# A change to a kernel

A Trainium2 kernel in Tile. Each change is traced through the code before it is run; then its result is given, and at the end why.

## The inputs

From the reference program:

~~~python
D_MODEL = 1024
BATCH = 1
SEQ = 512
DEPTH = 2
DEC_BATCH = 8
DEC_SEQ = 16
PAST_LEN = 256
CHUNK = 64
HEAD_DIM = 64
H_A = 8
H_B = 8
H_C = 8
H_D = 8
D_A = H_A * HEAD_DIM
D_B = H_B * HEAD_DIM
D_C = H_C * HEAD_DIM
D_D = H_D * HEAD_DIM
RWKV_W_LORA = 64
RWKV_A_LORA = 64
RWKV_G_LORA = 128
A_COLS = 3 * D_A + RWKV_W_LORA + RWKV_A_LORA + RWKV_G_LORA
B_COLS = 3 * D_B + H_B
AB_COLS = A_COLS + B_COLS
C_COLS = 3 * D_C
D_COLS = 4 * D_D
CD_COLS = C_COLS + D_COLS
FOX_Q_BLOCK = 128
BAND_CHUNKS = 8
BAND = BAND_CHUNKS * CHUNK
REL_CLIP = 128
D_FF = 2816
CONV_W = 3
N_AB = (DEPTH + 1) // 2
N_CD = DEPTH // 2
RMS_EPS = 1e-6
GN_EPS = 64e-5
ATTN_SCALE = HEAD_DIM ** -0.5
kernel_name = 'hybrid_streaming_encoder_step'
STATE_NAMES = ('fox_k', 'fox_v', 'fox_logf', 'rwkv', 'rwkv_shift', 'chunk_k', 'chunk_v', 'hgrn', 'ffn_conv')
~~~

The reference program's inputs, by name, type and shape:

~~~text
x_prompt: float32 [1, 512, 1024]
x_sample: float32 [8, 16, 1024]
c_prompt: float32 [1, 1024]
c_sample: float32 [8, 1024]
cache_fox_k: float32 [1, 8, 256, 8, 64]
cache_fox_v: float32 [1, 8, 256, 8, 64]
cache_fox_logf: float32 [1, 8, 256, 8]
state_rwkv: float32 [1, 8, 8, 64, 64]
state_rwkv_shift: float32 [1, 8, 1792]
cache_chunk_k: float32 [1, 8, 256, 8, 64]
cache_chunk_v: float32 [1, 8, 256, 8, 64]
state_hgrn: float32 [1, 8, 8, 64, 64]
state_ffn_conv: float32 [2, 8, 2, 5632]
ada_w: float32 [2, 2, 1024, 3072]
ada_b: float32 [2, 2, 3072]
norm_mix_g: float32 [2, 1024]
norm_ffn_g: float32 [2, 1024]
ab_w_in: float32 [1, 1024, 3336]
rwkv_mu: float32 [1, 1792]
rwkv_w0: float32 [1, 512]
rwkv_w2: float32 [1, 64, 512]
rwkv_a0: float32 [1, 512]
rwkv_a2: float32 [1, 64, 512]
rwkv_g2: float32 [1, 128, 512]
rwkv_k_k: float32 [1, 512]
rwkv_k_a: float32 [1, 512]
rwkv_r_k: float32 [1, 8, 64]
rwkv_lnx_g: float32 [1, 512]
rwkv_lnx_b: float32 [1, 512]
fox_b_f: float32 [1, 8]
ab_w_out: float32 [1, 1024, 1024]
cd_w_in: float32 [1, 1024, 3584]
chunk_rel_bias: float32 [1, 8, 257]
hgrn_lb_table: float32 [2, 512]
hgrn_norm_g: float32 [1, 512]
cd_w_out: float32 [1, 1024, 1024]
ffn_w_up: float32 [2, 1024, 5632]
ffn_conv_w: float32 [2, 3, 5632]
ffn_conv_b: float32 [2, 5632]
ffn_w_down: float32 [2, 2816, 1024]
final_norm_g: float32 [1024]
~~~

## The kernel

This version passes the check below. Parts that the changes do not touch are left out, as marked.

~~~python
from contextlib import ExitStack, contextmanager
from itertools import chain
import numpy as np
import concourse.bass as bass
import concourse.tile as tile
from concourse import mybir
F32 = mybir.dt.float32
F32R = mybir.dt.float32r
U8 = mybir.dt.uint8
AF = mybir.ActivationFunctionType
ALU = mybir.AluOpType
AX = mybir.AxisListType
PSUM = bass.MemoryType.PSUM
DRAM = bass.MemoryType.DRAM
D = 1024
NP = 512
NB = 8
TS = 16
NT = NP + NB * TS
HF = NT // 2
NPH = NP - HF
KD = D // 128
DFF = 2816
KF = DFF // 128
KGS = (8, 7, 7)
NU = NT // 64
BIG = 1e30
CDEC = float(np.exp(-0.5))
LN2 = float(np.log(2.0))
PPL = [("mu", 14), ("w0", 4), ("a0", 4), ("k_k", 4), ("k_a", 4), ("r_k", 4), ("lnx_g", 4), ("lnx_b", 4),
       ("nm0", 8), ("nm1", 8), ("nf0", 8), ("nf1", 8), ("fin", 8),
       ("cw0", 132), ("cw1", 132), ("cb0", 44), ("cb1", 44), ("lbt", 8), ("hng", 4), ("adab", 96), ("fbf", 1)]
PPO = {}
# ... lines 34 to 37 left out
PPN = _o
# ... lines 39 to 89 left out
CST = constants()
CSO = {}
# ... lines 92 to 95 left out
CSN = _o
class K:
    pass
class Streams:
    def __init__(self, tc):
        self.tc, self.at, self.cur, self.phase = tc, {}, 3, 0
        tc.cur_priority = 300000
    def next(self):
        self.phase += 1
        self.at = {}
        self.tc.cur_priority = 1000000 * self.phase + 100000 * self.cur
    @contextmanager
    def __call__(self, n):
        old, phase = self.cur, self.phase
        self.at[old] = self.tc.cur_priority
        self.cur = n
        self.tc.cur_priority = self.at.get(n, 1000000 * phase + 100000 * n)
        yield
        self.at[n] = self.tc.cur_priority
        self.cur = old
        self.tc.cur_priority = self.at[old]
H = (slice(0, 64), slice(64, 128))
def body(tc, A, mix=(True, True), ffn=True):
    nc = tc.nc
    with ExitStack() as ctx:
        k = K()
        lane = Streams(tc)
        const = ctx.enter_context(tc.tile_pool(name="const", bufs=1))
        wp = ctx.enter_context(tc.tile_pool(name="wp", bufs=2))
        act = ctx.enter_context(tc.tile_pool(name="act", bufs=1))
        sm = ctx.enter_context(tc.tile_pool(name="sm", bufs=2))
        dr = ctx.enter_context(tc.tile_pool(name="dr", bufs=1, space=DRAM))
        pl = ctx.enter_context(tc.tile_pool(name="pl", bufs=2, space=PSUM))
        pm = ctx.enter_context(tc.tile_pool(name="pm", bufs=2, space=PSUM))
        pf = ctx.enter_context(tc.tile_pool(name="pf", bufs=1, space=PSUM))
        V, S, G, T = nc.vector, nc.scalar, nc.gpsimd, nc.tensor
        dma = nc.sync.dma_start
        def mm(name="mm", stage="A"):
            return pm.tile([128, 512], F32, tag="mm" + stage, name=name, bufs=2 if stage == "A" else 1)
        def fm(name="fm", b=0):
            return pf.tile([128, 512], F32, tag="fm%d" % b, name=name)
        def lm(name="lin"):
            return pl.tile([128, 512], F32, tag="lin", name=name)
        C = {}
        def cload(pool, names):
            for n in names:
                o, w = CSO[n]
                C[n] = pool.tile([128, w], F32, name="c_" + n)
                dma(C[n], A["cst"][:, o:o + w])
        cT = const.tile([128, KD, 9], F32, name="cT")
        dma(cT, A["cT"])
        csT = const.tile([128, KD, 32], F32, name="csT")
# ... lines 148 to 150 left out
        def ln_set():
            with tc.issue_after(last_silu[0].ins):
                pre[0] = S.preload_act_table_set("natural_log_exp_and_others")
        def after_pre():
            return tc.issue_after(pre[0].ins)
        x = {}
        k.tags = {"x": ("a0", "a1"), 0: ("a2", "a3"), 1: ("a4", "a5")}
        def a10(tag, name, dt=F32, shape=(KD, HF)):
            return act.tile([128, *shape], dt, tag=tag, name=name)
        def xalloc():
            for h in range(2):
                x[h] = a10(k.tags["x"][h], f"x{h}")
        def xk(h, kk):
            return x[h][:, kk]
        def xload(src, halves=(0, 1)):
            for h in halves:
                for q in (slice(0, 4), slice(4, 8)):
                    dma(x[h][:, q], src[:, q, h * HF:(h + 1) * HF])
        xalloc()
        xload(A["xT"], (0,))
        pp = const.tile([128, PPN], F32, name="pp")
        dma(pp, A["pp"])
        cload(const, ["ident", "ones", "cols"])
        ident = C["ident"]
        blkr = const.tile([128, 128], F32R, name="blkr")
        blk = sm.tile([128, 256], F32, tag="ada_e", name="blk", bufs=1)[:, 0:128]
# ... lines 177 to 179 left out
        def headsum(ps, t, hi, lo):
            V.tensor_tensor(lo, t, hi.bitcast(F32), op=ALU.subtract)
            for c, a in enumerate((hi, lo)):
                T.matmul(ps[:, 0:HF], blkr, a, start=c == 0, stop=c == 1)
            return ps[:, 0:HF]
        eps, gneps, nrb, one = (C["cols"][:, i:i + 1] for i in range(4))
        def P(n, i=0, w=1):
            o, _ = PPO[n]
            return pp[:, o + i:o + i + w]
        ada_cm = {}
        def ada_steps(l, s, groups=(0, 1, 2)):
            if (l, s) not in ada_cm:
                ada_cm[l, s] = sm.tile([128, 24, 9], F32, tag="ada_cm", name="ada_cm", bufs=2)
            t = ada_cm[l, s]
            i = 2 * l + s
            for g in groups:
                ps = fm("ada")
                for kk in range(KD):
                    w = wp.tile([128, 1024], F32, tag="wraw", name="wada", bufs=4)
                    k.wada = dma(w, A["ada_w"][l, s, kk * 128:(kk + 1) * 128, g * 1024:(g + 1) * 1024]).ins
                    for j in range(4):
                        T.matmul(ps[32 * j:32 * j + 32, 0:256], csT[:, kk, :], w[:, j * 256:(j + 1) * 256],
                                 start=kk == 0, stop=kk == KD - 1, tile_position=(0, 32 * j))
                    if kk < KD - 1:
                        yield
                e = sm.tile([128, 256], F32, tag="ada_e", name="ada_e", bufs=1)
                S.copy(e, ps[:, 0:256])
                pt = fm("adat", 1)
                for m in range(2):
                    T.transpose(pt[:, m * 128:(m + 1) * 128], e[:, m * 128:(m + 1) * 128], ident)
                pv = pt[:, 0:256].rearrange("p (m j r) -> p j m r", m=2, j=4)
                o = t[:, g * 8:(g + 1) * 8, :].rearrange("p (j m) r -> p j m r", j=4)
                b = P("adab", i * 24 + g * 8, 8).rearrange("p (j m) -> p j m", j=4)
                for m in range(2):
                    V.tensor_tensor(o[:, :, m], pv[:, :, m, 0:9], b[:, :, m:m + 1].to_broadcast([128, 4, 9]), op=ALU.add)
                if g == 1:
                    gn = P("nm%d" % l if s == 0 else "nf%d" % l, 0, 8)
# ... lines 217 to 219 left out
        def ada(l, s, groups=(0, 1, 2)):
            for _ in ada_steps(l, s, groups):
                pass
        def stepper(n, *gens, ln=None):
            g = chain(*gens)
            def steps(n):
                with lane(lane.cur if ln is None else ln):
                    for _ in range(n):
                        next(g, None)
            def hook(_):
                steps(n)
            hook.rest = lambda: steps(1000)
            return hook
        def rstd_half(h):
            acc = [None, None]
            for kk in range(KD):
                sq = sm.tile([128, HF], F32, tag="n", name="sq", bufs=5)
                S.activation(sq, xk(h, kk), AF.Square)
                i = kk % 2
                if acc[i] is None:
                    acc[i] = sq
                else:
                    (G if i else V).tensor_tensor(acc[i], acc[i], sq, op=ALU.add)
            V.tensor_tensor(acc[0], acc[0], acc[1], op=ALU.add)
            st = mm("st")
            T.matmul(st[:, 0:HF], C["ones"], acc[0], start=True, stop=True)
            r = sm.tile([128, HF], F32, tag="rstd", name="rstd", bufs=2)
            with after_pre():
# ... lines 248 to 250 left out
        def norm_half(l, s, h, extra=None):
# ... lines 252 to 255 left out
            for kk in range(KD):
                t = sm.tile([128, HF], F32, tag="n", name="nt", bufs=5)
# ... lines 258 to 264 left out
                V.tensor_tensor(hl[:, kk], t, hh[:, kk].bitcast(F32), op=ALU.subtract)
                if extra is not None:
                    extra(h, kk, t)
            return hh, hl
        def norm(l, s):
            n = [norm_half(l, s, h) for h in range(2)]
            return [a for a, _ in n], [b for _, b in n]
        def linear(wd, units, nk, ah, al, evac, hook=None, head=2, tail=2, halves=(0, 1), side=3):
# ... lines 273 to 276 left out
            def split(n):
                u, i, ms = steps[n]
                w = len(ms) * nk * 128
                r = wp.tile([128, KD * 128], F32, tag="wraw", name="wraw", bufs=4)
                dma(r[:, :w], wd(u)[:, i * nk * 128:i * nk * 128 + w])
                wh = wp.tile([128, KD * 128], F32R, tag="whi", name="whi", bufs=2)
                wl = wp.tile([128, KD * 128], F32R, tag="wlo", name="wlo", bufs=2)
                S.copy(wh[:, :w], r[:, :w])
                V.tensor_tensor(wl[:, :w], r[:, :w], wh[:, :w].bitcast(F32), op=ALU.subtract)
                wts[n] = (wh, wl)
            def half(n, h):
                wh, wl = wts[n]
                for j, m in enumerate(steps[n][2]):
                    ps = lm()
                    c = 0
                    for kk in range(nk):
                        for (w, a) in ((wh, ah), (wh, al), (wl, ah)):
                            T.matmul(ps[:, 0:HF], w[:, (j * nk + kk) * 128:(j * nk + kk + 1) * 128], a(h, kk),
                                     start=c == 0, stop=c == 3 * nk - 1)
                            c += 1
                    with lane(side):
                        evac(m, h, ps[:, 0:HF])
            N = len(steps)
# ... lines 300 to 305 left out
            for g in groups:
                again = len(g) > 2
                if not again:
                    with lane(side):
                        for n in g:
                            split(n)
                for h in halves:
                    for n in g:
# ... lines 314 to 316 left out
                        half(n, h)
                        if hook and h == halves[-1]:
                            hook(n)
        def resid(l, s):
            m = ada_cm[l, s]
            def ev(o, h, ps):
                npr = HF if h == 0 else NPH
                xx = xk(h, o)
                V.scalar_tensor_tensor(xx[:, :npr], ps[:, :npr], m[:, 16 + o, 0:1], xx[:, :npr], op0=ALU.mult, op1=ALU.add)
                if h == 1:
                    t = sm.tile([128, NB, TS], F32, tag="rs", name="rs", bufs=2)
                    V.tensor_tensor(t, ps[:, npr:].rearrange("p (b t) -> p b t", b=NB),
                                    m[:, 16 + o, 1:9].unsqueeze(2).to_broadcast([128, NB, TS]), op=ALU.mult)
                    G.tensor_tensor(xx[:, npr:], xx[:, npr:], t.rearrange("p b t -> p (b t)"), op=ALU.add)
            return ev
        def ffn_layer(l):
            hi, lo = norm(l, 1)
            with tc.tile_pool(name="ffn", bufs=1) as fp:
                cvs = fp.tile([128, 44, NB, 2], F32, name="cvs")
                dma(cvs, A["cvs"][l])
                cvo = fp.tile([128, 44, 9, 2], F32, name="cvo")
                ow = PPO["cw%d" % l][0]
                ob = PPO["cb%d" % l][0]
                UW = 2 + NP + NB * 18
                cur = {}
                gs = {}
                def vs(a):
                    base = a[:, NP + 2:NP + 2 + 7 * 18 + 16]
                    return bass.AP(tensor=base.tensor, offset=base.offset, ap=[base.ap[0], [18, NB], [1, TS]])
                def evac(o, h, ps):
                    if h == 0:
                        u = fp.tile([128, UW], F32, tag="u", name="u", bufs=8)
                        cur[o] = u
                        us = u[:, 2 + NP:].rearrange("p (b t) -> p b t", b=NB)
                        G.memset(u[:, 0:2], 0.0)
                        G.tensor_copy(us[:, :, 0:2], cvs[:, o])
                        S.copy(u[:, 2:2 + HF], ps)
                        return
                    u = cur.pop(o)
                    us = u[:, 2 + NP:].rearrange("p (b t) -> p b t", b=NB)
                    S.copy(u[:, 2 + HF:2 + NP], ps[:, :NPH])
# ... lines 358 to 360 left out
                    t = fp.tile([128, UW - 2], F32, tag="t", name="t", bufs=4)
# ... lines 362 to 364 left out
                    if o < KF:
                        last_silu[0] = S.activation(t, t, AF.Silu)
                        cur["a"] = t
                        return
                    a = cur["a"]
                    g = fp.tile([128, NT], F32, tag="g", name="g", bufs=2)
                    V.tensor_tensor(g[:, :NP], a[:, :NP], t[:, :NP], op=ALU.mult)
                    V.tensor_tensor(g[:, NP:].rearrange("p (b t) -> p b t", b=NB), vs(a), vs(t), op=ALU.mult)
                    i = o - KF
                    gh = fp.tile([128, NT], F32R, tag="gh", name="gh", bufs=10)
                    gl = fp.tile([128, NT], F32R, tag="gl", name="gl", bufs=10)
# ... lines 376 to 378 left out
                def up(p0, p1, **kw):
                    linear(lambda u: A["w_up"][l, p0 + u], [[p, p + KF] for p in range(p0, p1)], KD,
                           lambda h, kk: hi[h][:, kk], lambda h, kk: lo[h][:, kk], evac, **kw)
                def down(gg, **kw):
                    k0, nk = sum(KGS[:gg]), KGS[gg]
                    linear(lambda u: A["w_dn"][l, u][:, k0 * 128:(k0 + nk) * 128], [[u] for u in range(KD)], nk,
                           lambda h, kk: gs[k0 + kk][0][:, h * HF:(h + 1) * HF],
                           lambda h, kk: gs[k0 + kk][1][:, h * HF:(h + 1) * HF], resid(l, 1), **kw)
                hook = stepper(2, ada_steps(1, 0)) if l == 0 else None
                up(0, 9, head=6, tail=1, hook=hook)
# ... lines 389 to 402 left out
        for l in range(2):
            if mix[l]:
                if l == 1 and not ffn:
                    ada(1, 0)
                (mixer0 if l == 0 else mixer1)(tc, A, k)
            if ffn:
                if not mix[l]:
                    ada(l, 1)
                ffn_layer(l)
        for h in range(2):
            r = rstd_half(h)
            for kk in range(KD):
                t = sm.tile([128, HF], F32, tag="n", name="nt", bufs=5)
# ... lines 416 to 418 left out
def out_proj(k, l, w, yd, tags, **kw):
    yh, yl = (k.a10(t, n, F32R, (4, NT)) for t, n in zip(tags, ("yh", "yl")))
    for h in range(2):
        hs = slice(h * HF, (h + 1) * HF)
        for i in range(4):
            y = k.sm.tile([128, HF], F32, tag="n", name="yb", bufs=5)
            k.dma(y, yd[i][:, hs])
            k.S.copy(yh[:, i, hs], y)
            k.V.tensor_tensor(yl[:, i, hs], y, yh[:, i, hs].bitcast(F32), op=ALU.subtract)
    k.linear(lambda u: w[u], [[2 * u, 2 * u + 1] for u in range(4)], 4,
             lambda h, kk: yh[:, kk, h * HF:(h + 1) * HF], lambda h, kk: yl[:, kk, h * HF:(h + 1) * HF], k.resid(l, 0), **kw)
def mixer0(tc, A, k):
    nc = tc.nc
    V, S, G, T, dma, mm, fm, P, C = k.V, k.S, k.G, k.T, k.dma, k.mm, k.fm, k.P, k.C
    ident, blk1, one = k.ident, k.blk1, k.one
    dr, act = k.dr, k.act
    fq, fk = ([[dr.tile([128, NP], F32, name=f"{n}{c}{p}") for p in range(4)] for c in range(2)] for n in ("fq", "fk"))
    fqs, fks = ([dr.tile([128, NT - NP], F32, name=f"{n}{p}") for p in range(4)] for n in ("fqs", "fks"))
    fv = [dr.tile([128, NT], F32, name=f"fv{p}") for p in range(4)]
    ydr = [dr.tile([128, NT], F32, name=f"ydr{p}") for p in range(8)]
    lfd = dr.tile([8, NT], F32, name="lfd")
    k.lane.next()
    with tc.tile_pool(name="mx", bufs=1) as mp:
        fw = mp.tile([128, 272], F32, tag="fl", name="fw", bufs=1)[:, 0:256].rearrange("p (k m) -> p k m", k=KD)
        V.memset(fw, 0.0)
        dma(fw[:, :, 0:8], A["fw"])
        w2a2 = mp.tile([128, 512], F32, name="w2a2")
        g2 = mp.tile([128, 512], F32, name="g2")
        shs = mp.tile([128, 14, NB], F32, name="shs")
        with tc.issue_after(k.wada):
            k.cload(mp, ["fsel"])
            dma(w2a2, A["w2a2"])
            k.cload(mp, ["scanm", "mp0", "mp1", "em", "em16"])
            dma(g2, A["g2"])
            dma(shs, A["shs"])
            k.cload(mp, ["ms", "colb", "caus"])
        sho = mp.tile([128, 14, 9], F32, name="sho")
        zl = mp.tile([128, 14], F32, name="zl")
        cur = {}
        def wt(name, w=HF, p=128):
            return mp.tile([p, w], F32, tag="wA", name=name, bufs=11)
        def extra(h, kk, t):
            if kk == 0:
                cur["fps"] = fm("fps")
            ps = cur["fps"]
            j = kk % 4
            T.matmul(ps[32 * j:32 * j + 32, 0:HF], fw[:, kk, :], t, start=kk < 4, stop=kk >= 4, tile_position=(0, 32 * j))
            if kk == KD - 1:
                e = wt("fe")
                S.copy(e, ps[:, 0:HF])
                p2 = fm("fps2", 1)
                T.matmul(p2[0:32, 0:HF], C["fsel"], e, start=True, stop=True)
                hs = slice(h * HF, (h + 1) * HF)
                yb = wt("fyb", p=8)
                S.activation(yb, p2[0:8, 0:HF], AF.Identity, bias=P("fbf")[0:8])
                ab = wt("fab", p=8)
                S.activation(ab, yb, AF.Abs)
                S.activation(ab, ab, AF.Exp, scale=-1.0)
                S.activation(ab, ab, AF.Ln, bias=one[0:8])
                V.tensor_scalar(yb, yb, 0.0, None, op0=ALU.min)
                V.tensor_tensor(yb, yb, ab, op=ALU.subtract)
# ... lines 480 to 482 left out
        def us(u):
            return slice(64 * u, 64 * u + 64)
        def sigm(o, src, bias):
            if bias is None:
                V.tensor_scalar(o, src, -43.0, None, op0=ALU.max)
            else:
                V.tensor_scalar(o, src, bias, -43.0, op0=ALU.add, op1=ALU.max)
            S.activation(o, o, AF.Exp, scale=-1.0)
            S.activation(o, o, AF.Ln, bias=one[0:o.shape[0]])
            S.activation(o, o, AF.Exp, scale=-1.0)
        def rwkv(p, hf, r, kz, v, lrt, grt, item):
            par = item % 2
            stage = ["A"]
            def wt(name, w=HF, dt=F32):
                return mp.tile([128, w], dt, tag="w" + stage[0], name=name, bufs={"A": 11, "B": 8, "C": 5}[stage[0]])
            def hsum(src, t, func, name, **kw):
                hi, lo = wt("hi", dt=F32R), wt("lo", dt=F32R)
                S.activation(hi, src, func, **kw)
                return k.headsum(mm(name, stage[0]), t, hi, lo)
            npu = 5 if hf == 0 else 3
            cs_ = slice(128 * p, 128 * p + 128)
            u0g = 5 * hf
            def m1(lhsT, rhs, name):
                ps = mm(name, stage[0])
                T.matmul(ps[:, 0:HF], lhsT, rhs, start=True, stop=True)
                return ps[:, 0:HF]
            s, a = wt("s"), wt("a")
# ... lines 510 to 527 left out
            cum, e1 = wt("cum"), wt("e1")
            V.tensor_tensor_scan(cum, C["scanm"][:, 128 * hf:128 * hf + HF], s, 0.0, op0=ALU.mult, op1=ALU.add)
            V.tensor_tensor(s, cum, s, op=ALU.subtract)
            S.activation(e1, cum, AF.Exp, scale=-CDEC)
            S.activation(s, s, AF.Exp, scale=-CDEC)
            S.activation(cum, cum, AF.Exp, scale=CDEC)
            ABM = k.a10("a%d" % par, "ABM", shape=(4, 5, 2, 64))
            AB = ABM[:, 0:2]
            AR, BK = AB[:, 0], AB[:, 1]
            uv = lambda z: z.rearrange("p (u t) -> p u t", t=64)
            V.scalar_tensor_tensor(AR[:, :, 0, :], uv(kk), -1.0, uv(s), op0=ALU.mult, op1=ALU.mult)
            V.tensor_tensor(AR[:, :, 1, :], uv(r), uv(e1), op=ALU.mult)
# ... lines 540 to 543 left out
            M = ABM[:, 2:4].rearrange("p a u s t -> p (a u s t)").rearrange("p (u h s t) -> p u h s t", u=5, h=2, s=2)
            E1 = mp.tile([128, 5, 64], F32, tag="E", name="E", bufs=2)
            Cc = mp.tile([128, 5, 16], F32, tag="Cc", name="Cc", bufs=2)
            for (u0, n, prompt) in (((0, 4, 1), (4, 1, 1)) if hf == 0 else ((0, 3, 1), (3, 2, 0))):
                for h in range(2):
                    ps = mm("sc", stage[0])
                    pv = ps.rearrange("p (u s t) -> p u s t", u=4, s=2)
                    for u in range(u0, u0 + n):
                        T.matmul(pv[H[h], u - u0], Bt[H[h], us(u)], AR[H[h], u], start=True, stop=True, tile_position=(64 * h, 64 * h))
                        T.matmul(pv[H[1 - h], u - u0], Kt[H[h], us(u)], AR[H[h], u], start=True, stop=True,
                                 tile_position=(64 * h, 64 * (1 - h)))
                    msk = C["mp%d" % h] if prompt else C["ms"]
                    V.tensor_tensor(M[:, u0:u0 + n, h].rearrange("p u s t -> p u (s t)"), ps.rearrange("p (u x) -> p u x", u=4)[:, 0:n],
# ... lines 557 to 559 left out
                    if prompt:
                        for i, o in enumerate((M[H[h], u0:u0 + n, h, 0, :], E1[H[h], u0:u0 + n])):
                            V.tensor_tensor(o, pv[H[h], 0:n, 0, :],
                                            C["em"][H[h], us(i)].unsqueeze(1).to_broadcast([64, n, 64]), op=ALU.mult)
            d1 = dr.tile([5, 128, 16], F32, tag="d1", name="d1", bufs=4)
            d2 = dr.tile([5, 128, 16], F32, tag="d2", name="d2", bufs=4)
            dma(d1.rearrange("u p i -> p u i"), Cc)
            At = mp.tile([40, 16, 16], F32, tag="At", name="At", bufs=1)
            dma(At.rearrange("p j i -> p (j i)"), d1.rearrange("u (x j) i -> (u x) (j i)", j=16))
            Tt = mp.tile([40, 16, 16], F32, tag="Tt", name="Tt", bufs=1)
            tmp = mp.tile([40, 64], F32, tag="Ttmp", name="Ttmp", bufs=1)
# ... lines 571 to 581 left out
            TB = mp.tile([128, 2, 5, 16], F32, tag="TB", name="TB", bufs=2)
# ... lines 583 to 586 left out
            rkb = mp.tile([128, 128], F32, tag="rkb", name="rkb", bufs=1)
            V.tensor_scalar(rkb, blk1, P("r_k", p), None, op0=ALU.mult)
            bon = mp.tile([128, HF], F32, tag="bon", name="bon", bufs=2)
            V.tensor_tensor(bon, m1(rkb, rk, "bon"), v, op=ALU.mult)
            npt = 64 * npu
            eL = mp.tile([128, 13], F32, tag="eL", name="eL", bufs=3)
            V.tensor_copy(eL[:, 0:npu], e1[:, 63:npt:64])
            if hf:
                V.tensor_copy(eL[:, 5:13], e1[:, npt + 15::16])
            Bh, Kh = wt("Bh"), wt("Kh")
            for (o, i_) in ((Bh, Bt), (Kh, Kt)):
                G.tensor_tensor(uv(o[:, :npt]), uv(i_[:, :npt]), eL[:, 0:npu].unsqueeze(2).to_broadcast([128, npu, 64]), op=ALU.mult)
                if hf:
                    b16 = lambda z: z[:, npt:].rearrange("p (b t) -> p b t", b=NB)
                    G.tensor_tensor(b16(o), b16(i_), eL[:, 5:13].unsqueeze(2).to_broadcast([128, NB, TS]), op=ALU.mult)
            Atm = mp.tile([128, HF], F32, tag="Atm", name="Atm", bufs=2)
            SAV = mp.tile([128, 5, 2, 64], F32, tag="SAV", name="SAV", bufs=2)
            ps = mm("trA", stage[0])
            for u in range(5):
                for h in range(2):
                    T.matmul(ps[H[h], us(u)], AR[H[h], u, 0, :], ident[H[h], H[h]], start=True, stop=True, tile_position=(64 * h, 64 * h))
            S.copy(Atm, ps[:, :HF])
            ps = mm("trV", stage[0])
            for u in range(5):
                for h in range(2):
                    T.matmul(ps[H[1 - h], us(u)], v[H[h], us(u)], ident[H[h], H[h]], start=True, stop=True,
                             tile_position=(64 * h, 64 * (1 - h)))
            pv = ps[:, :HF].rearrange("p (u t) -> p u t", t=64)
            S.copy(SAV[64:128, :, 0, :], pv[64:128])
            S.copy(SAV[0:64, :, 1, :], pv[0:64])
            for (u0, n) in ((0, 4), (4, 1)):
                ps = mm("trB", stage[0])
                pv = ps.rearrange("p (u h t) -> p u h t", u=4, h=2)
                for u in range(u0, u0 + n):
                    for h in range(2):
                        T.matmul(pv[H[h], u - u0, h, :], Bh[:, us(u)], ident[:, H[h]], start=True, stop=True, tile_position=(0, 64 * h))
                        T.matmul(pv[H[1 - h], u - u0, h, :], Kh[:, us(u)], ident[:, H[h]], start=True, stop=True,
                                 tile_position=(0, 64 * (1 - h)))
                S.copy(BK[:, u0:u0 + n], pv[:, 0:n])
            def each(u0, n, lhs, rhs, name):
                ps = mm(name, stage[0])
                for u in range(u0, u0 + n):
                    for h in range(2):
                        T.matmul(ps[H[h], us(u - u0)], lhs(u, h), rhs(u, h), start=True, stop=True, tile_position=(64 * h, 64 * h))
                return ps[:, 0:64 * n]
            sl = lambda t_: (lambda u, h: t_[H[h], us(u)])
            stage[0] = "B"
            U = wt("U")
            ps = mm("U", stage[0])
            for u in range(5):
                for h in range(2):
                    T.matmul(ps[H[h], us(u)], M[H[1 - h], u, h, 0, :], SAV[H[1 - h], u, h, :], start=True, stop=True,
                             tile_position=(64 * (1 - h), 64 * h))
            S.copy(U, ps[:, :HF])
            TT, D16 = wt("TT"), wt("D16")
            for i, o in enumerate((TT, D16)):
                V.tensor_tensor(o.rearrange("p (u c i) -> p u c i", u=5, c=4), TB[:, i].unsqueeze(2).to_broadcast([128, 5, 4, 16]),
                                C["em16"].unsqueeze(1).unsqueeze(3).to_broadcast([128, 5, 4, 16]), op=ALU.mult)
            DT = TT
            Pm = wt("Pm")
            S.copy(Pm[:, :npt], each(0, npu, lambda u, h: M[H[h], u, h, 0, :], sl(D16), "P1"))
            T32T, T32 = wt("T32T"), wt("T32")
            V.tensor_tensor(T32[:, :npt], each(0, npu, sl(DT), sl(Pm), "T32"), D16[:, :npt], op=ALU.add)
            V.tensor_tensor(T32T[:, :npt], each(0, npu, sl(Pm), sl(DT), "T32T"), DT[:, :npt], op=ALU.add)
            P2 = wt("P2")
            S.copy(P2[:, :npt], each(0, npu, lambda u, h: E1[H[h], u], sl(T32), "P2"))
            V.tensor_tensor(TT[:, :npt], each(0, npu, sl(P2), sl(T32T), "TT"), T32T[:, :npt], op=ALU.add)
            W1, W2 = wt("W1"), wt("W2")
            S.copy(W1, each(0, 5, sl(Atm), sl(TT), "W1"))
            S.copy(W2, each(0, 5, sl(TT), sl(U), "W2"))
            if hf:
                rwo = mp.tile([128, 9, 64], F32, tag="rwo", name="rwo", bufs=1)
            stage[0] = "C"
            y = wt("y")
            Sa = [None] * 5
            def sa_evac(ps, u):
                for h in range(2):
                    V.tensor_tensor(SAV[H[h], u, h, :], ps[H[h], 0:64], W2[H[h], us(u)], op=ALU.add)
            for c in range(npu):
                Sa[c] = cur.get(("S", p))
                if Sa[c] is not None:
                    sa_evac(each(c, 1, sl(W1), lambda u, h: Sa[c][H[h]], "SA"), c)
                else:
                    for h in range(2):
                        V.tensor_copy(SAV[H[h], 0, h, :], W2[H[h], 0:64])
                ps = mm("Sn", stage[0])
                for h in range(2):
                    T.matmul(ps[H[h], 0:64], BK[:, c, h, :], SAV[:, c, h, :], start=True, stop=True, tile_position=(0, 64 * h))
                o = rwo[:, 0, :] if hf and c == npu - 1 else mp.tile([128, 64], F32, tag="St", name="St", bufs=12)
                if Sa[c] is not None:
                    V.scalar_tensor_tensor(o, Sa[c], eL[:, c:c + 1], ps[:, 0:64], op0=ALU.mult, op1=ALU.add)
                else:
                    V.tensor_copy(o, ps[:, 0:64])
                cur["S", p] = o
            ps = mm("Y", stage[0])
            for c in range(npu):
                for h in range(2):
                    T.matmul(ps[H[h], us(c)], SAV[:, c, h, :], M[:, c, h, 1, :], start=c == 0, stop=False, tile_position=(0, 64 * h))
            for c in range(npu):
                for h in range(2):
                    if Sa[c] is not None:
                        T.matmul(ps[H[h], us(c)], Sa[c][H[h]], AR[H[h], c, 1, :], start=False, stop=c == npu - 1, tile_position=(64 * h, 64 * h))
            S.copy(y[:, :npt], ps[:, :npt])
            if hf:
                S0 = mp.tile([128, NB, 64], F32, tag="S0", name="S0")
                with tc.issue_after(k.wada):
                    dma(S0, A["st_rw"][p])
                ps = mm("SAs", stage[0])
                for u in (3, 4):
                    b0 = 4 * (u - 3)
                    W1m = wt("W1m", 256)
                    V.tensor_tensor(W1m.rearrange("p (b t) -> p b t", b=4), W1[:, us(u)].unsqueeze(1).to_broadcast([128, 4, 64]),
                                    C["colb"].rearrange("p (b t) -> p b t", b=4), op=ALU.mult)
                    for b in range(4):
                        for h in range(2):
                            T.matmul(ps[H[h], us(u - 3)], W1m[H[h], 64 * b:64 * b + 64], S0[H[h], b0 + b, :], start=b == 0, stop=b == 3,
                                     tile_position=(64 * h, 64 * h))
                for h in range(2):
                    V.tensor_tensor(SAV[H[h], 3:5, h, :], ps[H[h], 0:128].rearrange("p (u t) -> p u t", u=2),
                                    W2[H[h], 192:320].rearrange("p (u t) -> p u t", u=2), op=ALU.add)
                ps = mm("Ss", stage[0])
                for u in (3, 4):
                    for h in range(2):
                        Sm = wt("Sm", 256)
                        V.tensor_tensor(Sm.rearrange("p (b v) -> p b v", b=4), SAV[:, u, h].unsqueeze(1).to_broadcast([128, 4, 64]),
                                        C["em16"].unsqueeze(2).to_broadcast([128, 4, 64]), op=ALU.mult)
                        T.matmul(ps[H[h], 256 * (u - 3):256 * (u - 2)], BK[:, u, h, :], Sm, start=True, stop=True, tile_position=(0, 64 * h))
                o = rwo[:, 1:9, :]
                G.tensor_tensor(o, S0, eL[:, 5:13].unsqueeze(2).to_broadcast([128, NB, 64]), op=ALU.mult)
                V.tensor_tensor(o, o, ps.rearrange("p (b v) -> p b v", b=NB), op=ALU.add)
                ps = mm("Ys", stage[0])
                for u in (3, 4):
                    for h in range(2):
                        T.matmul(ps[H[h], us(u - 3)], SAV[:, u, h, :], M[:, u, h, 1, :], start=u == 3, stop=False, tile_position=(0, 64 * h))
                for u in (3, 4):
                    for b in range(4):
                        for h in range(2):
                            T.matmul(ps[H[h], 64 * (u - 3) + 16 * b:64 * (u - 3) + 16 * b + 16], S0[H[h], 4 * (u - 3) + b, :],
                                     AR[H[h], u, 1, 16 * b:16 * b + 16], start=False, stop=u == 4 and b == 3, tile_position=(64 * h, 64 * h))
                S.copy(y[:, 192:320], ps[:, 0:128])
                dma(A["o_rw"][:, p], rwo)
            V.scalar_tensor_tensor(y, m1(blk1, y, "mean"), -1.0 / 64, y, op0=ALU.mult, op1=ALU.add)
            sq = wt("sq2")
            S.activation(sq, y, AF.Square)
# ... lines 731 to 736 left out
            V.tensor_tensor(y, m1(g2[:, cs_], grt, "g2"), y, op=ALU.mult)
            dma(ydr[p][:, hf * HF:(hf + 1) * HF], y)
        ZW = (1 + HF, 1 + NPH + NB * 17)
        items = [0]
        def evz(m, h, ps):
            z = mp.tile([128, ZW[1]], F32, tag="z", name="z", bufs=2)
            pers = m in (12, 13)
            o = mp.tile([128, HF], F32, tag="lr%d" % m, name="zlr", bufs=m - 11) if pers else mp.tile([128, HF], F32, tag="rkv", name="zs", bufs=9)
            d = mp.tile([128, ZW[1]], F32, tag="d", name="d", bufs=1)
# ... lines 746 to 765 left out
            if m == 12:
# ... lines 767 to 769 left out
                V.tensor_scalar(t, t, 2.0, -1.0, op0=ALU.mult, op1=ALU.add)
                cur["lr", h] = o
            elif m == 13:
                sigm(o, o, None)
                cur["g", h] = o
            else:
                cur["rkv"[m // 4], h] = o
                if m >= 8:
                    with k.lane(0):
                        rwkv(m - 8, h, cur["r", h], cur["k", h], cur["v", h], cur["lr", h], cur["g", h], items[0])
                    items[0] += 1
        def evf(m, h, ps):
            i, p = divmod(m - 14, 4)
            npr = HF if h == 0 else NPH
            o = mp.tile([128, HF], F32, tag="f", name="f", bufs=2)
# ... lines 785 to 799 left out
        def lin(units, halves, hook=None):
            k.linear(lambda i: A["w_ab"][units[i]], [AB_ORDER[2 * u:2 * u + 2] for u in units], KD,
                     lambda h, kk: hi[h][:, kk], lambda h, kk: lo[h][:, kk],
                     lambda m, h, ps: evz(m, h, ps) if m < 14 else evf(m, h, ps), head=1, tail=1, halves=halves, side=2, hook=hook)
        hi[0], lo[0] = k.norm_half(0, 0, 0, extra)
        lin([0], (0,))
# ... lines 806 to 814 left out
        cum = mp.tile([8, NP], F32, tag="cb0", name="cumf", bufs=1)
        dma(cum, lfd[:, :NP])
        V.tensor_tensor_scan(cum, one[0:8].to_broadcast([8, NP]), cum, 0.0, op0=ALU.mult, op1=ALU.add)
        cumd = dr.tile([8, NP], F32, name="cumd")
        dma(cumd, cum)
        pst = fm("cq")
        for i in range(4):
            T.transpose(pst[:, 8 * i:8 * i + 8], cum[:, 128 * i:128 * i + 128], ident[0:8, 0:8])
        ncq = mp.tile([128, 4, 8], F32, name="ncq")
        S.activation(ncq.rearrange("p a b -> p (a b)"), pst[:, 0:32], AF.Copy, scale=-1.0)
        def prep(head, t):
            dma(t, cumd[head].partition_broadcast(128))
            return t
        def addend(head, i, t, o):
            if i:
                S.activation(o[:, :128 * i], t[:, :128 * i], AF.Identity, bias=ncq[:, i, head:head + 1])
            V.scalar_tensor_tensor(o[:, 128 * i:128 * i + 128], t[:, 128 * i:128 * i + 128], ncq[:, i, head:head + 1],
                                   C["caus"], op0=ALU.add, op1=ALU.add)
            return o[:, :128 * (i + 1)]
        with k.lane(1):
            attn_prompt(A, k, mp, ydr, 4, fq, fk, fv, prep, addend, room(k, mp, k.tags[0]))
        lc = mp.tile([128, 272], F32, tag="fl", name="lc", bufs=1)[0:64]
# ... lines 837 to 842 left out
        cqd = dr.tile([64, 16], F32, name="cqd")
        ncs = mp.tile([64, 16], F32, name="ncs")
        V.tensor_scalar(ncs, lc[:, 256:272], -1.0, None, op0=ALU.mult)
        dma(cqd, ncs)
        def sprep(r):
            rb, bm = r[:, 0:384], r[0:64, 384:640]
            cur["sb"] = (r[:, 384:512], r[:, 512:640])
            for (d, n) in ((rb, "rb"), (bm[:, 0:128], "bm16"), (bm[:, 128:256], "bmbig")):
                o, w = CSO[n]
                dma(d, A["cst"][0:d.shape[0], o:o + w])
            V.tensor_copy(rb[0:64, 0:256], lc[:, 0:256])
            V.tensor_tensor(rb[0:64, 256:384].rearrange("p (b t) -> p b t", b=NB), lc[:, 256:272].unsqueeze(1).to_broadcast([64, NB, TS]),
                            bm[:, 0:128].rearrange("p (b t) -> p b t", b=NB), op=ALU.mult)
            V.tensor_tensor(rb[0:64, 256:384], rb[0:64, 256:384], bm[:, 128:256], op=ALU.add)
            cur["rb"] = rb
        def sbias(b, ps):
            sb = cur["sb"][b % 2]
            o, _ = CSO["sb"]
            dma(sb, A["cst"][:, o + 128 * b:o + 128 * b + 128])
            dma(sb[96:97, :], cqd[8 * b:8 * b + 8].rearrange("x t -> (x t)").unsqueeze(0))
            T.matmul(ps[:, 0:384], sb[0:97, :], cur["rb"][0:97, :], start=True, stop=False)
        with k.lane(1):
            for _ in attn_sample(A, k, mp, ydr, 4, fqs, fks, fv, sprep, sbias, None, "c_fk", "c_fv", k.tags[1], k.lm):
# ... lines 866 to 872 left out
def room(k, mp, tags):
    r, f = (k.a10(t, "ra", d, (5, 512)) for t, d in zip(tags, (F32R, F32)))
    extra = [mp.tile([128, 512], F32R if i == 0 else F32, tag="cb%d" % i, name="room", bufs=1) for i in range(5)]
    return [r[:, i] for i in range(5)] + extra[:1], [f[:, i] for i in range(5)] + extra[1:]
def parts(k, pool, ps, scale, bufs):
    o = [pool.tile([128, HF], F32R, tag="f", name="f", bufs=bufs) for _ in range(2)]
    k.S.activation(o[0], ps, AF.Copy, scale=scale)
    k.V.scalar_tensor_tensor(o[1], ps, scale, o[0].bitcast(F32), op0=ALU.mult, op1=ALU.subtract)
    return o
def attn_prompt(A, k, mp, ydr, slot, dq, dk, dv, prep, addend, room):
    V, S, G, T, dma, fm, C = k.V, k.S, k.G, k.T, k.dma, k.fm, k.C
    ident = k.ident
    (qs0, qs1, kh0, kh1, kl0, kl1), (v, vt, s0, s1, p0, p1, cb0, cb1, y) = room
    qs, kh, kl = (qs0, qs1), (kh0, kh1), (kl0, kl1)
    vt = vt.rearrange("p (a b) -> p a b", a=4)
    s_, pt, cb = (s0, s1), (p0, p1), (cb0, cb1)
    def front(p, i, h):
        n = 128 * (i + 1)
        st = mp.tile([128, 2], F32, tag="st", name="st", bufs=4)
        ad = addend(2 * p + h, i, cb[h], s_[h])
        ps = fm("qk", 0)
        nn = max(n, 256)
        for c, kp in enumerate((kh, kl)):
            T.matmul(ps[:, :nn], qs[h][:, 128 * i:128 * i + 128], kp[h][:, :nn], start=c == 0, stop=c == 1)
        V.tensor_tensor_reduce(s_[h][:, :n], ps[:, :n], ad, 1.0, 3e38, op0=ALU.add, op1=ALU.min, accum_out=st[:, 0:1])
        S.activation(s_[h][:, :n], s_[h][:, :n], AF.Exp, scale=-1.0, bias=st[:, 0:1], accum_out=st[:, 1:2])
        V.reciprocal(st[:, 1:2], st[:, 1:2])
        V.tensor_scalar(s_[h][:, :n], s_[h][:, :n], st[:, 1:2], None, op0=ALU.mult)
    def turn(i, h):
        n = 128 * (i + 1)
        ps = fm("ptr", 1)
        for j in range(i + 1):
            T.transpose(ps[:, 128 * j:128 * j + 128], s_[h][:, 128 * j:128 * j + 128], ident)
        S.copy(pt[h][:, :n], ps[:, :n])
    def back(p, i):
        ps = fm("av", 1)
        for j in range(i + 1):
            for h in range(2):
                T.matmul(ps[H[h], 0:128], vt[:, j, 64 * h:64 * h + 64], pt[h][:, 128 * j:128 * j + 128], start=j == 0, stop=j == i,
                         tile_position=(0, 64 * h))
        V.tensor_copy(y[:, 128 * i:128 * i + 128], ps[:, 0:128])
        if i == 3:
            dma(ydr[slot + p][:, :NP], y)
    todo = None
    for p in range(4):
# ... lines 918 to 924 left out
        for i in range(4):
            front(p, i, 0)
            if todo is not None:
                turn(todo[1], 1)
                back(*todo)
            if i == 0:
                ps = fm("vt", 1)
                for j in range(4):
                    T.transpose(ps[:, 128 * j:128 * j + 128], v[:, 128 * j:128 * j + 128], ident)
                S.copy(vt.rearrange("p a b -> p (a b)"), ps)
            front(p, i, 1)
# ... lines 936 to 939 left out
def attn_sample(A, k, mp, ydr, slot, dq, dk, dv, sprep, sbias, sadd, ck, cv, tags, bank):
    V, S, G, T, dma, _, C, act = k.V, k.S, k.G, k.T, k.dma, k.lm, k.C, k.act
    ident = k.ident
    r0 = k.a10(tags[0], "r0", shape=(2560,))
    qbd = r0[:, 0:1024].rearrange("p (a b h t) -> p a b h t", a=4, b=NB, h=2)
# ... lines 945 to 955 left out
    ps = bank("vts")
    for p in range(4):
        T.transpose(ps[:, 128 * p:128 * p + 128], ysm[:, p, :], ident)
    S.copy(vs.rearrange("p a t -> p (a t)"), ps)
    yield
    def front(b):
        s_ = ss[b % 2]
        kc = k.wp.tile([128, 1024], F32, tag="wraw", name="kc", bufs=4)
        vc = k.wp.tile([128, 1024], F32, tag="wraw", name="vc", bufs=4)
# ... lines 965 to 967 left out
        ps = bank("sqk")
        if sbias is not None:
            sbias(b, ps)
        for p in range(4):
            lhs = qbd[:, p, b].rearrange("p h t -> p (h t)")
            o = ps[32 * p:32 * p + 32]
            T.matmul(o[:, 0:256], lhs, kc[:, p, :], start=sbias is None, stop=sbias is None, tile_position=(0, 32 * p))
            T.matmul(o[:, 256:384], lhs, ks[:, p, :], start=sbias is None, stop=True, tile_position=(0, 32 * p))
        st = mp.tile([128, 2], F32, tag="sst", name="sst", bufs=3)
        if sadd is not None:
            sadd(b, ps, s_, st)
            src = s_
# ... lines 980 to 982 left out
        S.activation(s_, src, AF.Exp, scale=-1.0, bias=st[:, 0:1], accum_out=st[:, 1:2])
        V.reciprocal(st[:, 1:2], st[:, 1:2])
        return b, s_, vc, st
    def back(b, s_, vc, st):
        ps = bank("sptr")
        for j in range(3):
            T.transpose(ps[:, 128 * j:128 * j + 128], s_[:, 128 * j:128 * j + 128], ident)
        pt = pts[b % 2]
        S.copy(pt, ps[:, :384])
        ps = bank("sav")
        for j in range(3):
            for p in range(4):
                T.matmul(ps[32 * p:32 * p + 32, 0:128], pt[:, 128 * j + 32 * p:128 * j + 32 * p + 32],
                         vc[:, j, 128 * p:128 * p + 128] if j < 2 else vs[:, p, :], start=j == 0, stop=j == 2, tile_position=(0, 32 * p))
        V.tensor_scalar(yo[b % 2], ps[:, 0:128], st[:, 1:2], None, op0=ALU.mult)
        ps = bank("syt")
        T.transpose(ps[:, 0:128], yo[b % 2], ident)
        pv = ps[:, 0:128].rearrange("p (a h t) -> p a h t", a=4, h=2)
        for h in range(2):
            V.tensor_copy(ysm[H[h], :, 16 * b:16 * b + 16], pv[H[h], :, h, :])
    todo = None
    for b in range(NB):
        f = front(b)
        if todo is not None:
            back(*todo)
        todo = f
# ... lines 1009 to 1013 left out
def mixer1(tc, A, k):
    nc = tc.nc
    V, S, G, T, dma, mm, fm, P, C = k.V, k.S, k.G, k.T, k.dma, k.mm, k.fm, k.P, k.C
    ident, blk1, one = k.ident, k.blk1, k.one
    dr, act = k.dr, k.act
    cq, ck = ([[dr.tile([128, NP], F32, name=f"{n}{c}{p}") for p in range(4)] for c in range(2)] for n in ("cq", "ck"))
    cqs, cks = ([dr.tile([128, NT - NP], F32, name=f"{n}{p}") for p in range(4)] for n in ("cqs", "cks"))
    cv = [dr.tile([128, NT], F32, name=f"cv{p}") for p in range(4)]
    ydr = [dr.tile([128, NT], F32, name=f"zdr{p}") for p in range(8)]
    def us(u):
        return slice(64 * u, 64 * u + 64)
    k.lane.next()
    with tc.tile_pool(name="hx", bufs=1) as mp:
        k.cload(mp, ["scanm", "em16", "win"])
        hl = mp.tile([128, 7, 64], U8, name="hl")
        hlf = k.wp.tile([128, 448], F32, tag="wraw", name="hlf", bufs=4)
        dma(hlf, A["cst"][:, CSO["hlev"][0]:CSO["hlev"][0] + 448])
        V.tensor_copy(hl.rearrange("p a b -> p (a b)"), hlf)
        lbv = mp.tile([128, 5, 4], F32, name="lbv")
        mx, e0, e1, lb, oml = (lbv[:, i] for i in range(5))
        t0, t1 = P("lbt", 0, 4), P("lbt", 4, 4)
        V.tensor_tensor(mx, t0, t1, op=ALU.max)
        V.tensor_tensor(e0, t0, mx, op=ALU.subtract)
        V.tensor_tensor(e1, t1, mx, op=ALU.subtract)
        S.activation(lbv[:, 1:3], lbv[:, 1:3], AF.Exp)
        V.tensor_tensor(mx, e0, e1, op=ALU.add)
        V.reciprocal(mx, mx)
        V.tensor_tensor(lb, e1, mx, op=ALU.mult)
        V.tensor_tensor(oml, e0, mx, op=ALU.mult)
        cur = {}
        hi, lo = {}, {}
        hi[0], lo[0] = k.norm_half(1, 0, 0)
        hi[1], lo[1] = k.norm_half(1, 0, 1)
        k.xdr = dr.tile([128, KD, NT], F32, name="xdr")
# ... lines 1048 to 1050 left out
        def silu(o, z, wt):
            t = wt("sg")
            V.tensor_scalar(t, z, -43.0, None, op0=ALU.max)
            S.activation(t, t, AF.Exp, scale=-1.0)
            S.activation(t, t, AF.Ln, bias=one)
            S.activation(t, t, AF.Exp, scale=-1.0)
            V.tensor_tensor(o, z, t, op=ALU.mult)
        def hgrn(p, hf, zq, zf, v, zg):
            npu = 5 if hf == 0 else 3
            stage = ["A"]
            def wt(name, w=HF, dt=F32):
                return mp.tile([128, w], dt, tag="w" + stage[0], name=name, bufs={"A": 16, "B": 9, "C": 7}[stage[0]])
# ... lines 1063 to 1085 left out
            eL = mp.tile([128, 13], F32, tag="eL", name="eL", bufs=2)
# ... lines 1087 to 1095 left out
            V.tensor_tensor(kh, kk, kh, op=ALU.mult)
            def each(u0, n, lhs, rhs, name, st="A"):
                ps = mm(name, st)
                for u in range(u0, u0 + n):
                    for h in range(2):
                        T.matmul(ps[H[h], us(u - u0)], lhs(u, h), rhs(u, h), start=True, stop=True, tile_position=(64 * h, 64 * h))
                return ps[:, 0:64 * n]
# ... lines 1103 to 1130 left out
            if hf:
                hgo = mp.tile([128, 9, 64], F32, tag="hgo", name="hgo", bufs=2)
            ps = each(0, npu, sl(kt), sl(vt), "KV", "B")
            Sa = [None] * 5
            for c in range(npu):
                Sa[c] = cur.get(("S", p))
                o = hgo[:, 0, :] if hf and c == npu - 1 else mp.tile([128, 64], F32, tag="St", name="St", bufs=14)
# ... lines 1138 to 1151 left out
            if hf:
                S0 = mp.tile([128, NB, 64], F32, tag="S0", name="S0", bufs=1)
# ... lines 1154 to 1185 left out
        def ev(m, h, ps):
            i, p = divmod(m, 4)
            if i < 3:
                npr = HF if h == 0 else NPH
                o = mp.tile([128, HF], F32, tag="f", name="f", bufs=6)
# ... lines 1191 to 1206 left out
            o = mp.tile([128, HF], F32, tag="z", name="z", bufs=12)
# ... lines 1208 to 1212 left out
        def lin(units, halves, hook=None):
            k.linear(lambda i: A["w_cd"][units[i]], [CD_ORDER[2 * u:2 * u + 2] for u in units], KD,
                     lambda h, kk: hi[h][:, kk], lambda h, kk: lo[h][:, kk], ev, head=1, tail=1, halves=halves, side=2, hook=hook)
# ... lines 1216 to 1220 left out
        sbt = mp.tile([128, 272], F32, name="sbt")
        dma(sbt, A["cbs"])
        S.activation(sbt, sbt, AF.Copy, scale=-1.0)
        V.tensor_copy(C["win"][:, 112:128], sbt[:, 256:272])
        def prep(head, t):
            dma(t, A["cbp"][head])
            V.tensor_scalar(t, t, -1.0, None, op0=ALU.mult)
            G.memset(t[0:64, 448:512], BIG)
            return t
        def addend(head, i, t, o):
            return t[:, 512 - 128 * (i + 1):]
        def sadd(b, ps, s_, st):
            V.tensor_tensor_reduce(s_[:, 0:256], ps[:, 0:256], sbt[:, 0:256], 1.0, 3e38, op0=ALU.add, op1=ALU.min, accum_out=st[:, 1:2])
            V.tensor_tensor_reduce(s_[:, 256:384], ps[:, 256:384], C["win"][:, 112 - 16 * b:240 - 16 * b], 1.0, st[:, 1:2],
                                   op0=ALU.add, op1=ALU.min, accum_out=st[:, 0:1])
# ... lines 1236 to 1246 left out
AB_ORDER = [12, 13] + [j for p in range(4) for i in (p, 4 + p, 8 + p) for j in (i,)] + [14 + i for p in range(4) for i in (p, 4 + p, 8 + p)]
CD_ORDER = [i for p in range(4) for i in (12 + p, 16 + p, 20 + p, 24 + p)] + [i for p in range(4) for i in (p, 4 + p, 8 + p)]
_OUTS = [("o_y", (128, 8, NT)), ("o_fk", (4, 128, NT)), ("o_fv", (4, 128, NT)), ("o_lf", (8, NT)),
# ... lines 1250 to 1275 left out
    def tiles(w):
        kd, n = w.shape
        return w.reshape(kd // 128, 128, n // 128, 128).transpose(2, 1, 0, 3)
# ... lines 1279 to 1287 left out
    two = lambda w: c(tiles(w).reshape(4, 2, 128, 2, 512).transpose(3, 0, 2, 1, 4).reshape(2, 4, 128, KD * 128))
# ... lines 1289 to 1311 left out
def unlayout(r):
# ... lines 1313 to 1327 left out
    P, S = [], []
# ... lines 1329 to 1333 left out
def kernel(**inputs):
# ... lines 1335 to 1338 left out
    for name, a in layout({n: np.asarray(v) for n, v in inputs.items()}).items():
        arrays[f"in_{name}_dram"] = a
        A[name] = nc.dram_tensor(f"in_{name}_dram", a.shape, mybir.dt.from_np(a.dtype), kind="ExternalInput").ap()
    for i, (name, shape) in enumerate(_OUTS):
        A[name] = nc.dram_tensor(f"out_{i}_dram", shape, F32, kind="ExternalOutput").ap()
# ... lines 1344 to 1348 left out
~~~

## The check

Each version is built for the chip and then run in the instruction-level simulator with its race detector on. The run must end, and the outputs must be finite and agree with the reference within bounds. A version can fail by a data race, a semaphore race, a deadlock, NaN or inf, wrong values, a read of memory that it has not written, or a refusal by the build. The simulator fills memory that was never written with NaN and refuses most reads of bytes that still belong to an earlier tile. Tile gives a tile its slot at its first write; tiles of one tag take their slots in the order in which the code first writes them, while other ready work may be reordered; a deadlock over slots is found when the kernel is built.

## Change 1, to the kernel above

~~~diff
--- before.py
+++ after.py
@@ -452,6 +452,9 @@
             dma(g2, A["g2"])
             dma(shs, A["shs"])
             k.cload(mp, ["ms", "colb", "caus"])
+        i64 = mp.tile([128, 64], F32, name="i64")
+        for h in range(2):
+            V.tensor_copy(i64[H[h]], ident[H[h], H[h]])
         sho = mp.tile([128, 14, 9], F32, name="sho")
         zl = mp.tile([128, 14], F32, name="zl")
         cur = {}
@@ -651,33 +654,39 @@
             P2 = wt("P2")
             S.copy(P2[:, :npt], each(0, npu, lambda u, h: E1[H[h], u], sl(T32), "P2"))
             V.tensor_tensor(TT[:, :npt], each(0, npu, sl(P2), sl(T32T), "TT"), T32T[:, :npt], op=ALU.add)
-            W1, W2 = wt("W1"), wt("W2")
+            c0 = 0 if ("S", p) in cur else 1
+            W1t = wt("W1t")
+            S.copy(W1t[:, 64 * c0:npt], each(c0, npu - c0, sl(TT), sl(Atm), "W1t"))
+            pv = each(0, 5, sl(TT), sl(U), "W2").rearrange("p (u t) -> p u t", t=64)
+            for h in range(2):
+                S.copy(SAV[H[h], :, h, :], pv[H[h]])
+            W1 = wt("W1")
             S.copy(W1, each(0, 5, sl(Atm), sl(TT), "W1"))
-            S.copy(W2, each(0, 5, sl(TT), sl(U), "W2"))
+            NS, GT = wt("NS"), wt("GT")
+            ps = mm("Sn", stage[0])
+            for c in range(npu):
+                for h in range(2):
+                    T.matmul(ps[H[h], us(c)], BK[:, c, h, :], SAV[:, c, h, :], start=True, stop=True, tile_position=(0, 64 * h))
+            S.copy(NS[:, :npt], ps[:, :npt])
+            ps = each(c0, npu - c0, sl(W1t), lambda u, h: BK[H[h], u, h, :], "GT")
+            for c in range(c0, npu):
+                V.scalar_tensor_tensor(GT[:, us(c)], i64, eL[:, c:c + 1], ps[:, us(c - c0)], op0=ALU.mult, op1=ALU.add)
             if hf:
                 rwo = mp.tile([128, 9, 64], F32, tag="rwo", name="rwo", bufs=1)
             stage[0] = "C"
             y = wt("y")
             Sa = [None] * 5
-            def sa_evac(ps, u):
-                for h in range(2):
-                    V.tensor_tensor(SAV[H[h], u, h, :], ps[H[h], 0:64], W2[H[h], us(u)], op=ALU.add)
             for c in range(npu):
                 Sa[c] = cur.get(("S", p))
-                if Sa[c] is not None:
-                    sa_evac(each(c, 1, sl(W1), lambda u, h: Sa[c][H[h]], "SA"), c)
-                else:
-                    for h in range(2):
-                        V.tensor_copy(SAV[H[h], 0, h, :], W2[H[h], 0:64])
-                ps = mm("Sn", stage[0])
-                for h in range(2):
-                    T.matmul(ps[H[h], 0:64], BK[:, c, h, :], SAV[:, c, h, :], start=True, stop=True, tile_position=(0, 64 * h))
                 o = rwo[:, 0, :] if hf and c == npu - 1 else mp.tile([128, 64], F32, tag="St", name="St", bufs=12)
                 if Sa[c] is not None:
-                    V.scalar_tensor_tensor(o, Sa[c], eL[:, c:c + 1], ps[:, 0:64], op0=ALU.mult, op1=ALU.add)
+                    V.tensor_tensor(o, each(c, 1, sl(GT), lambda u, h: Sa[c][H[h]], "St"), NS[:, us(c)], op=ALU.add)
                 else:
-                    V.tensor_copy(o, ps[:, 0:64])
+                    G.tensor_copy(o, NS[:, us(c)])
                 cur["S", p] = o
+            pv = each(c0, npu - c0, sl(W1), lambda u, h: Sa[u][H[h]], "SA").rearrange("p (u t) -> p u t", t=64)
+            for h in range(2):
+                V.tensor_tensor(SAV[H[h], c0:npu, h, :], pv[H[h]], SAV[H[h], c0:npu, h, :], op=ALU.add)
             ps = mm("Y", stage[0])
             for c in range(npu):
                 for h in range(2):
@@ -703,7 +712,7 @@
                                      tile_position=(64 * h, 64 * h))
                 for h in range(2):
                     V.tensor_tensor(SAV[H[h], 3:5, h, :], ps[H[h], 0:128].rearrange("p (u t) -> p u t", u=2),
-                                    W2[H[h], 192:320].rearrange("p (u t) -> p u t", u=2), op=ALU.add)
+                                    SAV[H[h], 3:5, h, :], op=ALU.add)
                 ps = mm("Ss", stage[0])
                 for u in (3, 4):
                     for h in range(2):
~~~

### Trace

1. The diff, hunk by hunk.
 - Hunk 1: new SBUF tile `i64` [128, 64] F32 in pool `mp` (256 B per partition), filled by two VectorE copies from the diagonal blocks of `ident`.
 - Hunk 2, stage B: `W2` disappears. `W1t`, `NS`, `GT` join tag `wB` (8 slots). `W1t`, W2, `W1`, `Sn`, `GT` go in turn through the one bank of `mmB`. W2's result goes directly into `SAV`.
 - Hunk 2, stage C: the per-chunk `SA`/`Sn` pair becomes one `St` matmul pair per chunk through `mmC`. A single batched `SA` follows the loop and adds into `SAV` in place. The first chunk's copy moves to GpSimd.
 - Hunk 3: the sample add reads `SAV[H[h], 3:5, h, :]` in place of `W2`.

2. `i64`. Writer: `V.tensor_copy(i64[H[h]], ident[H[h], H[h]])`. For h=0 this takes rows 0:64, columns 0:64; for h=1 rows 64:128, columns 64:128. Both blocks are 64×64 identities, so `i64` holds an identity in each half. `ident` comes from `cload(const, ["ident", ...])` long before. All 128 partitions are written before any read. One input, one output, both SBUF and in the same quadrant. The loop variable `h` sits in the function scope of `mixer0`, while `extra`, `rwkv`, `evz` take or bind their own. Space: growth is 256 B; the total cannot be formed because widths in `constants` and several tiles are left out.

3. `c0`. `c0 = 0 if ("S", p) in cur else 1`. Does it agree with `Sa`? In the same call `Sa[c] = cur.get(("S", p))`, and nothing between changes `cur`. First call for a pair: c0=1, Sa[0]=None, Sa[1..4] set by `cur["S", p] = o`. Second half: c0=0 and Sa[0..2] are all tiles. So `Sa[c] is not None` is exactly `c >= c0`, whatever the order in which the halves arrive.

4. `W1t`. `each(c0, npu - c0, sl(TT), sl(Atm), "W1t")` writes columns us(u-c0).
 - hf=0: u=1..4 into PSUM columns 0:256; the copy goes to `W1t[:, 64:320]`, 256 wide.
 - hf=1: u=0..2, 192 columns into `W1t[:, 0:192]`.
 Columns 0:64 stay unwritten when c0=1. Does anybody read them? The only reader is `each(c0, npu - c0, sl(W1t), ...)`, which begins at u=c0. No.

5. W2 into `SAV`. `S.copy(SAV[H[h], :, h, :], pv[H[h]])`: both sides [64, 5, 64]. Does it hit the V halves? Those were written by `S.copy(SAV[64:128, :, 0, :], ...)` and `S.copy(SAV[0:64, :, 1, :], ...)`; the new writes go to partitions 0:64 with h=0 and 64:128 with h=1, the complement. The earlier reader of the V halves, matmul U, reads `SAV[H[1 - h], u, h, :]`, disjoint too. After this the whole of `SAV` is finite.

6. `Sn`. For c=0..npu-1, K=128 matmuls into `ps[H[h], us(c)]`: 320 columns or 192, inside one 512-column bank. Each has start and stop set. The Trainium skill's PSUM page says that a first matmul clears written-bits of the whole bank on its quadrants but no data; as no group here accumulates over several matmuls, the neighbours' data survive. The h=0 and h=1 columns lie in quadrants 0-1 and 2-3. The copy reads `ps[:, :npt]`, all written.

7. `GT` operands. `lambda u, h: BK[H[h], u, h, :]` is [64, 64] at base 64h, with `W1t[H[h], us(u)]` at the same base and tile_position (64h, 64h). `BK` was written for all five units by `S.copy(BK[:, u0:u0 + n], pv[:, 0:n])`. VectorE then takes `i64` (SBUF), scalar `eL[:, c:c + 1]`, and `ps[:, us(c - c0)]`: a single PSUM tensor input, which is legal. For hf=0, c=4 reads columns 192:256, the last of the 256 written.

8. Is the recurrence the same? A matmul gives lhsT.T @ rhs. The old one: W1 = AtmᵀTT, SA = W1ᵀS = TTᵀ·Atm·S, SAV = SA + W2, and S' = eL∘S + BK_BᵀSAV + BK_KᵀV. The new one: W1t = TTᵀAtm; GT = diag(eL) + W1tᵀBK_B = diag(eL) + AtmᵀTT·BK_B. Then GTᵀS = eL∘S + BK_Bᵀ·TTᵀ·Atm·S. NS = BK_BᵀW2 + BK_KᵀV. The sum is S'. Is the B part really at `H[h]`? `pv[H[h], u - u0, h, :]` receives `Bh`, `pv[H[1 - h], ...]` receives `Kh`. Yes. `eL` runs along the partition, the key channel, and GT's partition is also the contracted channel of S, so the diagonal is placed correctly. All is fp32; only the association changes, and the decayed factor `Kh`/`Bh` is used as before.

9. Stage C loop. hf=0: c=0 does `G.tensor_copy(o, NS[:, us(0)])`, SBUF to SBUF, legal on GpSimd. c=1: matmul with `GT[H[h], 64:128]` and `Sa[1]`, then add `NS[:, 64:128]`. c=4 likewise. hf=1: c=2 writes `rwo[:, 0, :]`, as formerly. The VectorE add has one PSUM and one SBUF input. Tile draws the dependence from GpSimd's write of `o` to the PE reader, a different engine, through its access tracking.

10. Batched `SA`. `each(c0, npu - c0, sl(W1), lambda u, h: Sa[u][H[h]], "SA")`: the lambda is called at once, with `Sa` complete. W1 covers all 5 units. Result columns 0:256 or 0:192; `pv[H[h]]` is [64, npu-c0, 64], matching `SAV[H[h], c0:npu, h, :]`. The in-place add uses identical access patterns for in1 and out, one PSUM input. It must come after `Sn` read `SAV`, otherwise NS would count SA twice: `Sn` is earlier in code and reads the same tile, so Tile orders that write after the read. `Y` comes later and sees the sum. For c=0 without state, `SAV` keeps W2, as the removed `tensor_copy` gave.

11. Samples. `SAV[H[h], 3:5, h, :]` holds W2 for units 3 and 4 from step 5; the batched add of hf=1 covers 0:3 only. So `ps + SAV` equals the old `ps + W2`. `W1[:, us(u)]` still exists. Lines 731 to 736 are left out and cannot be checked for a leftover `W2`; the printed ones have none.

12. `wB` slots. First writes: U, TT, D16, Pm, T32 and T32T, P2, W1t fill 8. The ninth, W1, needs a release: D16, Pm, T32, T32T, P2 are finished after TT, and U after W2's matmuls, all earlier in code. NS and GT then also have free slots. Going into the next item, W1, NS and GT remain live until stage C, leaving 5 slots; the next item's later stage-B tiles may wait. Can that close a cycle? Stage C of the earlier item uses `mmC`, `wC`, `St`, `rwo`, none taken by a later item's stage B. Executed in code order, live tiles never exceed 8: 7 plus W1t at most, then W1, NS, GT and W1t. No cycle.

13. PSUM and `St`. `mmB` has one bank: W1t is evacuated by its copy, W2 by the two `SAV` copies, W1 and `Sn` by copies, GT by the vector ops, each before the next first write. `mmC`: every `St` is read by its add before the next, then SA, then Y. `St` has 12 slots; Sa tiles were held until Y before, so their lifetime is unchanged.

14. Weighing. No fault follows from the printed lines. The riskiest new access is the in-place `SAV` update after `Sn`; it closes because `Sn` reads the tracked tile before it in code, and because `SAV[H[h], c0:npu, h, :]` starts from the W2 written by the `S.copy`. The remaining doubt is the 256 B of `i64` against a total that cannot be formed. The forecast is a pass.

Verdict before the run: it passes the check (chance of passing: 90 in 100).

### Result

The version passed the check. It also gave the right result on a Trainium2 chip.

## Why change 1 passed

A near version failed with a data race:

~~~text
PsumBankConflict: PSUM bank conflict (core 0): PE WRITE(Sn_1021) and the earlier PE WRITE(Sn_1021) both use PSUM bank 5, partitions 0-31, and nothing orders them: the earlier instruction is PE instruction #743 and engine PE is only synchronized with PE instructions through #737. PSUM collision: two Tensor Engine matmuls from different row tiles (stationary operands at SBUF partitions 0 and 64, tiling mode 64x64) write the same PSUM bank quadrant (partitions 0-63 and 0-63) without ordering. The PE array runs different row tiles of one tiling mode concurrently; on trn2 this is NRT error 1004 (PSUM_COLLISION) at 4 or more fp32 columns per matmul and silently wrong sums at 1-2 columns.
[cut]
~~~

From that version to this one (the hunks that bear on the fault; one other is left out):

~~~diff
--- before.py
+++ after.py
@@ -653,11 +656,20 @@
             V.tensor_tensor(TT[:, :npt], each(0, npu, sl(P2), sl(T32T), "TT"), T32T[:, :npt], op=ALU.add)
             c0 = 0 if ("S", p) in cur else 1
-            W1, W1t, GT = wt("W1"), wt("W1t"), wt("GT")
+            W1t = wt("W1t")
             S.copy(W1t[:, 64 * c0:npt], each(c0, npu - c0, sl(TT), sl(Atm), "W1t"))
             pv = each(0, 5, sl(TT), sl(U), "W2").rearrange("p (u t) -> p u t", t=64)
             for h in range(2):
                 S.copy(SAV[H[h], :, h, :], pv[H[h]])
-            S.copy(GT[:, 64 * c0:npt], each(c0, npu - c0, sl(W1t), lambda u, h: BK[H[h], u, h, :], "GT"))
+            W1 = wt("W1")
             S.copy(W1, each(0, 5, sl(Atm), sl(TT), "W1"))
+            NS, GT = wt("NS"), wt("GT")
+            ps = mm("Sn", stage[0])
+            for c in range(npu):
+                for h in range(2):
+                    T.matmul(ps[H[h], us(c)], BK[:, c, h, :], SAV[:, c, h, :], start=True, stop=True, tile_position=(0, 64 * h))
+            S.copy(NS[:, :npt], ps[:, :npt])
+            ps = each(c0, npu - c0, sl(W1t), lambda u, h: BK[H[h], u, h, :], "GT")
+            for c in range(c0, npu):
+                V.scalar_tensor_tensor(GT[:, us(c)], i64, eL[:, c:c + 1], ps[:, us(c - c0)], op0=ALU.mult, op1=ALU.add)
             if hf:
                 rwo = mp.tile([128, 9, 64], F32, tag="rwo", name="rwo", bufs=1)
@@ -665,18 +677,11 @@
             y = wt("y")
             Sa = [None] * 5
-            ps = mm("Sn", stage[0])
             for c in range(npu):
                 Sa[c] = cur.get(("S", p))
                 o = rwo[:, 0, :] if hf and c == npu - 1 else mp.tile([128, 64], F32, tag="St", name="St", bufs=12)
-                for g in range(2):
-                    for h in range(2):
-                        T.matmul(ps[H[h], us(c)], BK[H[h ^ g], c, h, :], SAV[H[h ^ g], c, h, :], start=g == 0, stop=g == 1 and Sa[c] is None,
-                                 tile_position=(64 * (h ^ g), 64 * h))
                 if Sa[c] is not None:
-                    for h in range(2):
-                        T.matmul(ps[H[h], us(c)], GT[H[h], us(c)], Sa[c][H[h]], start=False, stop=True, tile_position=(64 * h, 64 * h))
-                    V.scalar_tensor_tensor(o, Sa[c], eL[:, c:c + 1], ps[:, us(c)], op0=ALU.mult, op1=ALU.add)
+                    V.tensor_tensor(o, each(c, 1, sl(GT), lambda u, h: Sa[c][H[h]], "St"), NS[:, us(c)], op=ALU.add)
                 else:
-                    V.tensor_copy(o, ps[:, us(c)])
+                    G.tensor_copy(o, NS[:, us(c)])
                 cur["S", p] = o
             pv = each(c0, npu - c0, sl(W1), lambda u, h: Sa[u][H[h]], "SA").rearrange("p (u t) -> p u t", t=64)
~~~

The easiest place to break was the bank of `Sn`, where the B-half and the V-half products of a chunk must be summed.

The near version split that sum over row halves: `BK[H[h ^ g], c, h, :]` with `tile_position=(64 * (h ^ g), 64 * h)`. For h=0, g=0 uses row tile 0 and g=1 row tile 64, both writing partitions 0-63 of one bank. The message reports that kind of pair: stationary operands at partitions 0 and 64, tiling mode 64x64, PE against PE. The likely pair is g=0 and g=1 of h=0; the message does not name the two calls. The state product added to the same columns too.

The rule comes from the message and the Trainium skill's PSUM page: different row tiles of one tiling mode must not write one bank and quadrant at once, and software must order them.

This version contracts all 128 rows in one matmul: `BK[:, c, h, :], SAV[:, c, h, :]` with `tile_position=(0, 64 * h)`. No second row tile exists. The kernel before the change used the same form for `Sn`. The state product moved to its own `St` bank at `(64 * h, 64 * h)`, so row tile 0 writes partitions 0-63 and row tile 64 writes 64-127. `NS` is then added by VectorE.

The trace in hindsight. The forecast was right. The deciding steps were 6, which recorded the K=128 matmuls into separate quadrants, and 8, whose algebra recounts correctly. Step 6 asked about written-bits and not about row tiles, and step 14 called the in-place `SAV` update the riskiest access, so the near version's hazard was never tested. Step 11 left `W2` in left-out lines open and step 2 left the 256 B of `i64` open; the pass settles both, and it settles the slot count of step 12 for the build.

To carry over. When a change splits a matmul's contraction into row halves that accumulate in one PSUM bank, check the row tile and the output quadrant of each `tile_position`: two row tiles of one tiling mode into one bank and quadrant need explicit ordering, while a single full-row matmul does not.
